# A change to a kernel

A Trainium2 kernel in raw Bass. Each change is traced through the code before it is run; then its result is given, and at the end why.

## The inputs

From the reference program:

~~~python
D_MODEL = 1024
BATCH = 1
SEQ = 512
DEPTH = 2
DEC_BATCH = 8
DEC_SEQ = 1
PAST_LEN = 256
PAGE_SIZE = 128
N_META = 16
D_MIX = D_MODEL
HEAD_DIM = 64
D_A = D_MIX // 2
N_HEADS_A = D_A // HEAD_DIM
ROPE_THETA = 500000.0
N_IDX_HEADS = 8
D_IDX = 32
TOPK_MAX = 256
Q_BLOCK = 128
D_B = D_MIX // 4
POOL_WINDOWS = (2, 4, 8, 16)
N_POOL_GROUPS = 4
POOL_GROUP = D_B // N_POOL_GROUPS
POOL_STATE = 16 - 1
D_C = D_MIX - D_A - D_B
CONV_WIDTH = 31
CONV_STATE = CONV_WIDTH - 1
EPS = 1e-6
IN_SPLITS = (D_A, D_A, D_A, D_A, N_IDX_HEADS * D_IDX, N_IDX_HEADS, D_IDX, D_B, D_B, D_C, D_C, D_C)
N_IN = 4 * D_A + N_IDX_HEADS * D_IDX + N_IDX_HEADS + D_IDX + 2 * D_B + 3 * D_C
kernel_name = 'hybrid_dsa_pool_conformer_step'
_drawn_inputs = setup_inputs
def setup_inputs(seed: int = 0) -> dict:
    key = jax.random.key(seed)
    ks = jax.random.split(key, 20)
    n_pages = PAST_LEN // PAGE_SIZE
    n_used = DEC_BATCH * n_pages
    n_phys = n_used + n_used // 4
    f32 = jnp.float32
    nrm = lambda k, shape, s: jax.random.normal(k, shape, f32) * s
    page_table = jax.random.permutation(ks[0], n_phys)[:n_used].reshape(DEC_BATCH, n_pages).astype(jnp.int32)
    return {
        'x_prompt': nrm(ks[1], (BATCH, SEQ, D_MODEL), 1.0),
        'x_sample': nrm(ks[2], (DEC_BATCH, DEC_SEQ, D_MODEL), 1.0),
        'cache_k': nrm(ks[3], (DEPTH, n_phys, PAGE_SIZE, N_HEADS_A, HEAD_DIM), 1.0),
        'cache_v': nrm(ks[4], (DEPTH, n_phys, PAGE_SIZE, N_HEADS_A, HEAD_DIM), 1.0),
        'cache_kidx': nrm(ks[5], (DEPTH, n_phys, PAGE_SIZE, D_IDX), 1.0),
        'state_pool': nrm(ks[6], (DEPTH, DEC_BATCH, POOL_STATE, D_B), 1.0),
        'state_conv': nrm(ks[7], (DEPTH, DEC_BATCH, CONV_STATE, D_C), 1.0),
        'page_table': page_table,
        'meta_tokens': nrm(ks[8], (N_META, D_MODEL), 1.0),
        'norm_g': 1.0 + nrm(ks[9], (DEPTH, D_MODEL), 0.02),
        'w_in': nrm(ks[10], (DEPTH, D_MODEL, N_IN), D_MODEL ** -0.5),
        'q_norm_g': 1.0 + nrm(ks[11], (DEPTH, HEAD_DIM), 0.02),
        'k_norm_g': 1.0 + nrm(ks[12], (DEPTH, HEAD_DIM), 0.02),
        'pool_w': nrm(ks[13], (DEPTH, N_POOL_GROUPS, POOL_GROUP, POOL_GROUP), POOL_GROUP ** -0.5),
        'pool_scale': 1.0 + nrm(ks[14], (DEPTH, D_B), 0.02),
        'conv_w': nrm(ks[15], (DEPTH, CONV_WIDTH, D_C), CONV_WIDTH ** -0.5),
        'conv_b': nrm(ks[16], (DEPTH, D_C), 0.02),
        'conv_norm_g': 1.0 + nrm(ks[17], (DEPTH, D_C), 0.02),
        'conv_norm_b': nrm(ks[18], (DEPTH, D_C), 0.02),
        'w_out': nrm(ks[19], (DEPTH, D_MIX, D_MODEL), D_MIX ** -0.5),
    }
def setup_inputs(seed=0):
    import zlib
    import numpy as np
    out = dict(_drawn_inputs(seed))
    spreads = {}
    factors = {'q_norm_g': 8.0,
     'k_norm_g': 3.055,
     'pool_scale': 5.687,
     'conv_b': 5.561,
     'conv_norm_g': 7.799,
     'conv_norm_b': 16.023}
    for name, (base, spread) in spreads.items():
        noise = np.random.default_rng([zlib.crc32(name.encode()), seed]).standard_normal(out[name].shape)
        drawn = base * np.exp(spread * noise) if base else spread * noise
        out[name] = __import__('jax').numpy.asarray(drawn.astype(out[name].dtype))
    for name, factor in factors.items():
        out[name] = (out[name] * factor).astype(out[name].dtype)
    return out
~~~

## The kernel

This version passes the check below. Parts that the changes do not touch are left out, as marked.

~~~python
from contextlib import ExitStack
import numpy as np
import concourse.bass as bass
from concourse import mybir
F32 = mybir.dt.float32
F32R = mybir.dt.float32r
I32 = mybir.dt.int32
ALU = mybir.AluOpType
ACT = mybir.ActivationFunctionType
AX = mybir.AxisListType
D_MODEL, SEQ, N_META, DEPTH = 1024, 512, 16, 2
N_SAMPLE, PAST, PAGE = 8, 256, 128
# ... lines 13 to 19 left out
POOL_STATE, CONV_STATE, CONV_W = 15, 30, 31
D_B = D_C = 256
NTOK = SEQ + N_META
TOK = NTOK + N_SAMPLE
HALF = TOK // 2
KC = D_MODEL // 128
START = [0, 16, 144, 272, 400]
ROWS = [16, 128, 128, 128, 128]
NT = len(START)
XCOL = [0, 24, 152, 280, 408]
ROWS_P = [N_SAMPLE + N_META, 128, 128, 128, 128]
XT = N_SAMPLE + TOK
SKIP = [N_SAMPLE, 0, 0, 0, 0]
MAXR = 128
SR = 128
WIDTH = [START[i] + ROWS[i] for i in range(NT)]
LN_ROWS = [128, 128, 128, 128, TOK - 512]
SENT = (-TOPK_P) % 8
# ... lines 38 to 42 left out
GROUPS = [("cv", C_CV, 256, 4), ("cg", C_CV + 256, 256, 4), ("idx", C_I, 296, 2), ("k", C_K, 512, 2), ("q", C_Q, 512, 2),
          ("v", C_V, 512, 2), ("ub", C_UB, 256, 4), ("gb", C_GB, 256, 4), ("gc", C_GC, 256, 4), ("ga0", C_GA, 256, 4),
          ("ga1", C_GA + 256, 256, 4)]
G = {name: g for g, (name, _, _, _) in enumerate(GROUPS)}
SLOTS_OF = [KC // per for _, _, _, per in GROUPS]
FIRST = [sum(SLOTS_OF[:g]) for g in range(len(GROUPS) + 1)]
LOADS = [(g, q) for g in range(len(GROUPS)) for q in range(SLOTS_OF[g])] + [(len(GROUPS) + g, q) for g in range(2) for q in range(2)]
# ... lines 50 to 55 left out
NTH = [1 + sum(1 for x in range(AHEAD, m) if slot(x) == slot(m)) for m in range(len(LOADS))]
REST_ON_POOL = [FIRST[G["q"]], FIRST[G["q"]] + 1, FIRST[G["v"]], FIRST[G["v"]] + 1] + list(range(FIRST[G["ub"]], FIRST[-1]))
PIPE = 5
def plan():
# ... lines 60 to 62 left out
    steps = [[] for _ in range(NT * HEADS + PIPE)]
# ... lines 64 to 72 left out
    for i in range(NT):
        steps[8 * i + 9].append(("meta", i, 0))
        steps[8 * i + 12].append(("turn", i, 0))
    return steps
PLAN = plan()
OUT_PART = [(0, HALF), (HALF, START[4]), (START[4], TOK)]
CONV_ORDER = [("conv", m, h) for m, h in ((0, 0), (1, 0), (0, 1), (1, 1), (2, 0), (2, 1), (3, 0), (3, 1))]
EARLY = (CONV_ORDER
         + [("idx", i, 0) for i in range(NT)]
         + [(n, i, 0) for n in ("k", "q", "v") for i in range(NT)])
UNITS = EARLY + [u for step in PLAN for u in step] + [("out", m, 2) for m in range(KC)]
NUM = {u: n for n, u in enumerate(UNITS)}
ON_ACT = ("idx", "k", "v", "q", "lnrow", "meta", "turn")
LAST_UNIT = [("conv", 1, 1), ("conv", 3, 1), ("idx", 4, 0), ("k", 4, 0), ("q", 4, 0), ("v", 4, 0), ("ub", 1, 1), ("ub", 3, 1),
             ("gc", 1, 1), ("ga", 1, 1), ("ga", 3, 1)]
OUT_UNITS = [("out", m, h) for h in range(3) for m in range(KC)]
Y_SPANS = [(XCOL[i], 128) for i in range(1, NT)] + [(0 + TOK, N_SAMPLE)]
Y_TURNS = [(0, 0), (0, 1), (1, 0), (1, 1), (2, 0), (2, 1), (3, 0), (4, 0), (3, 1), (4, 1)]
Y_NEEDS = [4, 8, 12, 16, 12, 16, 20, 20, 24, 24]
Y_AFTER = [0, 0, 1, 1, 2, 2, 5, 5, 7, 7]
# ... lines 93 to 98 stand in the diff
K_END = K_SUM + 4
ACC_END = len(PIECES) + 4
GATES = [(u, {"ub": 2, "gc": 6, "ga": 0}[u[0]] + u[1]) for step in PLAN for u in step
         if u[0] in ("gc", "ga") or u[0] == "ub" and u[1] >= 2]
GATE_OF = {u: g for g, (u, _) in enumerate(GATES)}
IX_K, IX_Q = 4, 4
PAIRED = sum(1 for i, _ in ITEMS if WIDTH[i] <= 512)
HIGH_AT = {1: 22, 2: 23, 3: 24, 4: 25, 7: 26, 8: 27, 13: 28, 14: 29}
REST_J = (3, 7)
TAPS_IDX, TAPS_K, TAPS_Q = 8, (3, 3, 3, 3, 3), (2, 2, 2, 1, 1)
NO_ROUND = (9, 10, 12, 16, 18)
EARLY_STEPS, EARLY_REST = 28, 5
CONV_END, PD_END, LN_END = 2 * CONV_W + 6, 14, 7
SD = {"isc": 3, "logit_in": 29, "negmax": 31, "etp": 34}
PV_STEPS, PV_KEEP, PV_SUM = (37, 39, 41, 43), (40, 43), 44
SX = {"pool_diff": 9, "pool_diff2": 10, "ln_diag": 12, "ln_mul": 16, "ln_tanh": 17, "pages": 18, "swish": 20, "index": 26,
      "index_turn": 27, "topk": 28, "logits": 32, "exp": 33, "norm": 34, "turn": 35, "keep": 36, "pv": 37, "ahead": 41, "gate": 44}
def constants():
    c = np.zeros((128, K_END), np.float32)
    c[:, :128] = np.eye(128)
    for i in range(NT):
        pos = np.full(128, float(PAST), np.float32)
        pos[SKIP[i]:ROWS_P[i]] = START[i] + np.arange(ROWS[i])
# ... lines 122 to 145 left out
    def did(self, ins):
        ins.then_inc(self.sem, self.step)
        self.n += self.step
        return ins
    def at(self, n):
        return self.sem, self.base + n
    def next_layer(self):
        self.base, self.n = self.base + self.n, 0
def program(nc, a, o):
    ctx = ExitStack()
    with ctx:
# ... lines 157 to 187 left out
        bias = sb("bias", 128, NT - 1, SENT + NTOK)
# ... lines 189 to 193 left out
        kz = sb("kz", 128, 3, 512)
        ksq = sb("ksq", 128, 2, 512)
        gam = sb("gam", 128, 2, 64)
        uext = sb("uext", 128, 2, CONV_STATE + NTOK)
        uxs = sb("uxs", 128, 2, N_SAMPLE, CONV_W)
        bufA = sb("bufA", 128, 2, 552)
        bufB = sb("bufB", 128, 2, 552)
        cc = sb("cc", 128, 2, TOK)
        ubx = sb("ubx", 128, 2, POOL_STATE + NTOK)
# ... lines 203 to 205 left out
        rel = sb("rel", 128, 2, 552)
# ... lines 207 to 214 left out
        cc_rows = cc[0:8, :, :].rearrange("p a b -> p (a b)")
# ... lines 216 to 220 left out
        pT = uext[:, :, :].rearrange("p a b -> p (a b)")[:, 0:2 * (NT - 1) * MAXR].rearrange("p (a b) -> p a b", a=2)
        ixp = bufB[:, 1, 0:512]
        smp = kz[:, 0, :]
# ... lines 224 to 233 left out
        conv_new = kz[:, 1, :]
        pool_new = kz[:, 2, :]
# ... lines 236 to 253 left out
        e8 = small[0:8, 134:142]
        etp = small[0:64, 142:150]
        snw = small[0:8, 150:158]
        m8s = small[0:8, 158:166]
        isc = small[:, 166:182]
# ... lines 259 to 264 stand in the diff
            xin += [flat_t[:, 0:D_MODEL], flat_t[:, D_MODEL:2 * D_MODEL]]
        yout = [W[:, x // 2, :, :].rearrange("p k n -> p (k n)")[:, D_MODEL * (x % 2):D_MODEL * (x % 2) + D_MODEL] for x in range(4)]
        yout.append(bias[:, 0:2, :].rearrange("p a n -> p (a n)")[:, 0:D_MODEL])
        sqt = bufB[:, :, 552 - HALF:552]
        def w_raw(m, ring=W):
            g, _ = LOADS[m]
            _, _, n, per = GROUPS[g]
# ... lines 272 to 274 left out
        def w_high(m, ring=W):
            g, _ = LOADS[m]
            _, _, n, per = GROUPS[g]
# ... lines 278 to 287 left out
        pin = kz[:, 0, 0:DEPTH * 128].rearrange("p (l n) -> p l n", l=DEPTH)
        pcw = kz[:, 1, 0:DEPTH * 256].rearrange("p (l n) -> p l n", l=DEPTH)
# ... lines 290 to 295 left out
        def first_sync(sp):
            x = a["x_prompt"][0]
            def x_load(i):
                if i == 0:
                    pre_x[0].did(sp.dma_start(xin[0][0:N_SAMPLE, :], a["x_sample"].rearrange("b t d -> (b t) d")))
                    pre_x[0].did(sp.dma_start(xin[0][N_SAMPLE:N_SAMPLE + N_META, :], a["meta_tokens"]))
                else:
                    pre_x[i].did(sp.dma_start(xin[i][0:128, :], x[128 * (i - 1):128 * i, :]))
            def first_w(m):
                _, c0, n, per = GROUPS[0]
# ... lines 306 to 314 left out
            pre_table.did(sp.dma_start(table[:, :], a["page_table"].rearrange("b n -> (b n)").unsqueeze(0)))
# ... lines 316 to 320 left out
        def first_turn(pe, i):
            pe.wait_ge(*pre_x[i].at(32 if i == 0 else 16))
            for g in range(2):
# ... lines 324 to 326 left out
                for j in range(4):
                    m = pe.transpose(A[:, n % 4, SR * j:SR * j + ROWS_P[i]],
                                     xin[i][0:ROWS_P[i], 128 * (4 * g + j):128 * (4 * g + j) + 128],
                                     ident[0:ROWS_P[i], 0:ROWS_P[i]])
                pre_turned.did(m)
        def first_tensor(pe):
# ... lines 333 to 336 left out
            for l in range(DEPTH):
                pe.transpose(R[:, l, 0:16], pin[0:16, l, :], ident[0:16, 0:16])
                for m in range(2):
                    t = pe.transpose(R[:, l, 16 + 31 * m:47 + 31 * m], pcw[0:CONV_W, l, 128 * m:128 * m + 128],
# ... lines 341 to 346 left out
        def first_vector(dve):
            def x_rest(i):
                for g in range(2):
                    src, part, again = x_piece(i, g)
# ... lines 351 to 366 left out
        def first_scalar(act):
# ... lines 368 to 370 left out
            pre_params.did(act.dma_start(pcw[0:CONV_W, :, :], a["conv_w"].rearrange("l j c -> j l c")))
            def x_high(i):
                for g in range(2):
                    src, part, again = x_piece(i, g)
                    act.wait_ge(*pre_turned.at(2 * i + g + 1))
                    if i == 0:
                        act.activation(x_hi[again], src[:, :, 0:N_SAMPLE], ACT.Copy)
                    pre_hi.did(act.activation(x_hi[part], src, ACT.Copy))
# ... lines 379 to 388 left out
            for i in range(NT):
                r = ROWS_P[i]
# ... lines 391 to 402 left out
        stats_s, var_s, rinv_s, diag_s, row_t, row_s = (stage(n) for n in (
            "sumsq_done", "var_done", "rinv_done", "diag_done", "row_turned", "row_kept"))
        rope_s, idxz_s, idxt_s, idxk_s = stage("idx_rope"), stage("idx_ready"), stage("idx_turned"), stage("idx_kept")
        ix_s, rel_s, acc_s, tk_s = stage("idx_dots"), stage("idx_relu"), stage("idx_acc"), stage("topk_step")
# ... lines 407 to 409 left out
        tanh_s, cv_s, conv_s = stage("tanh_done"), stage("conv_in_ready"), stage("conv_tap")
# ... lines 411 to 434 left out
        def wait_evac(eng, u):
            s, n = ev_of[u]
            eng.wait_ge(*s.at(n))
        def wait_loaded(eng, m):
            eng.wait_ge(*w_in_s[slot(m)].at(16 * NTH[m]))
        def wait_split(eng, l, m):
            on_pool = sum(1 for x in REST_ON_POOL if x <= m)
            if m < AHEAD:
                eng.wait_ge(*(next_lo.at(0) if l else pre_w_lo.at(4 * m + 4)))
                return
            if m in REST_ON_POOL:
                eng.wait_ge(*lo2_s.at(on_pool))
# ... lines 447 to 453 stand in the diff
        next_w, next_hi, next_lo = queue("next_w_loaded"), stage("next_w_high"), stage("next_w_rest")
        xd_s, sqr_s, sa_s, xn_s = stage("sample_x_again"), stage("residual_square"), stage("residual_sumsq"), stage("last_x")
        yt_s, yk_s, yd_s, y_out = stage("y_turned"), stage("y_kept_act"), stage("y_kept_dve"), queue("y_stored")
        NUM_D = {u: n for u, (s, n) in ev_of.items() if s is evD}
# ... lines 458 to 463 left out
        def w_source(l, m):
            g, q = LOADS[m]
            _, c0, n, per = GROUPS[g]
            return a["w_in"][l].rearrange("(k p) n -> p k n", p=128)[:, per * q:per * q + per, c0:c0 + n]
        def sync_layer(sp, l):
# ... lines 469 to 473 left out
            def w_load(m):
                g, q = LOADS[m]
                if BEFORE[m] is not None:
# ... lines 477 to 479 left out
                    else:
                        sp.wait_ge(*free_s.at(sum(1 for x in LOADS[:BEFORE[m] + 1] if x[0] < len(GROUPS) and x[1] < SLOTS_OF[x[0]] - 1)))
                if g < len(GROUPS):
                    src, dst = w_source(l, m), w_raw(m)
                else:
                    src = dr(l, "w_out").rearrange("a (k p) n -> p (a k) n", p=128)[:, 4 * q:4 * q + 4, 512 * (g - len(GROUPS)):][:, :, 0:512]
                    dst = W[:, slot(m), :, :]
                w_in_s[slot(m)].did(sp.dma_start(dst, src))
            def kv_load(n):
# ... lines 489 to 494 left out
                src = a[name][l:l + 1, bass.ds(pages[page], 1)].rearrange("a b p h d -> (a b p) (h d)")
                kv_s[n % 4].did(sp.dma_start(KV[:, n % 4, :], src))
            def store(dst, src):
                store_s.did(sp.dma_start(dst, src))
            def w_first():
                for m in range(AHEAD, 6):
                    if l and m < 4:
                        sp.wait_ge(*unit_s.at(NUM["out", 3, 2] + 1 - len(UNITS)))
# ... lines 503 to 511 left out
            gam_s.did(sp.dma_start(gam[:, 0, :], dr(l, "k_norm_g").broadcast_to([128, HD])))
            gam_s.did(sp.dma_start(gam[:, 1, :], dr(l, "q_norm_g").broadcast_to([128, HD])))
# ... lines 514 to 517 left out
            store(dr(l, "new_conv_sample")[:, :, 0:CONV_STATE - 1, :], dr(l, "state_conv")[:, :, 1:CONV_STATE, :])
# ... lines 519 to 587 left out
            sp.wait_ge(*acc_s.at(ACC_END))
            sp.wait_ge(*kqt_s.at(2 * NT))
            wbc_s.did(sp.dma_start(wbc.rearrange("p (b h) -> p b h", b=8), z_dram[:, 384:392].unsqueeze(0).broadcast_to([128, 8, 8])))
            sp.wait_ge(*pd_s.at(PD_END))
# ... lines 592 to 600 left out
            for b in range(6):
                if b == 5:
                    sp.wait_ge(*ln_s.at(LN_END))
# ... lines 604 to 627 left out
        def pool_layer(pool, l):
# ... lines 629 to 692 left out
            pool.wait_ge(*cv_s.at(4))
# ... lines 694 to 712 left out
            pool.wait_ge(*pd_s.at(PD_END))
# ... lines 714 to 728 left out
            if l + 1 < DEPTH:
                for q, (_, m, h) in enumerate(OUT_UNITS):
                    pool.wait_ge(*sqr_s.at(q + 1))
                    lo, hi = OUT_PART[h]
                    part = row[:, N_SAMPLE + lo:N_SAMPLE + hi]
                    if m:
                        sa_s.did(pool.tensor_tensor(part, part, sqt[:, m % 2, 0:hi - lo], ALU.add))
                        pool.wait_ge(*sa_s.at(sa_s.n))
                sa_s.did(pool.tensor_copy(row[:, 0:N_SAMPLE], row[:, TOK:XT]))
        def scalar_layer(act, l):
            prm, prm_h = params[:, l, :], prm_half[:, l, :]
            def copy(out, in_, scale=1.0):
                return act.activation(out, in_, ACT.Copy, scale=scale)
            def high(m):
# ... lines 743 to 745 left out
                for j in range(per):
                    gain = prm[:, per * q + j:per * q + j + 1]
# ... lines 748 to 758 left out
            def idx_evac(i):
                r, k = ROWS_P[i], bank(("idx", i, 0))
                wait_unit(act, ("idx", i, 0))
                copy(zi[0:r, i, 0:256], R[0:r, k, 0:256], rinv[0:r, i:i + 1])
                copy(zi[0:r, i, 256:288], R[0:r, k, 264:296], rinv[0:r, i:i + 1])
                evA.did(copy(zi[0:r, i, 384:392], R[0:r, k, 256:264], rinv[0:r, i:i + 1]))
            act.wait_ge(*row_t.at(1))
            row_s.did(copy(row[:, 0:START[4]], A[:, 2, N_SAMPLE:XCOL[4]]))
            row_s.did(copy(row[:, NTOK:TOK], A[:, 2, 0:N_SAMPLE]))
            row_s.did(copy(row[:, START[4]:NTOK], A[:, 3, 16:16 + SR]))
            def half_tanh(c):
                wait_evac(act, ("conv", 2 + c, 1))
# ... lines 771 to 774 left out
            st_k.did(copy(uxs[:, :, :, 0:CONV_STATE], A[:, 0, 0:480].rearrange("p (c b j) -> p c b j", c=2, b=8)))
# ... lines 776 to 785 left out
            for i in range(NT):
                act.wait_ge(*idxt_s.at(i + 1))
                idxk_s.did(copy(qkT[:, :, START[i]:START[i] + ROWS[i]],
                                A[:, i % 2, 0:384].rearrange("p (c t) -> p c t", c=3)[:, :, SKIP[i]:ROWS_P[i]]))
            def kq_evac(n):
                w, i = divmod(n, NT)
                u, r = (("k", "q")[w], i, 0), ROWS_P[i]
# ... lines 793 to 801 left out
                copy(kz[0:r, n % 3, :], R[0:r, bank(u), :], rinv[0:r, i:i + 1])
                if n >= 2:
                    act.wait_ge(*kss_s.at(n - 1))
                evA.did(act.activation(ksq[0:r, n % 2, :], R[0:r, bank(u), :], ACT.Square, scale=rinv[0:r, i:i + 1]))
            def kq_keep(n):
# ... lines 807 to 819 stand in the diff
            p = 0
            for i in range(NT):
                for _ in range(IX_K):
                    relu(p)
                    p += 1
# ... lines 825 to 833 left out
            for i in range(NT):
                for _ in range(IX_Q):
# ... lines 836 to 845 left out
            for i in range(NT):
                wait_unit(act, ("v", i, 0))
                evA.did(copy(V[0:ROWS_P[i], i, :], R[0:ROWS_P[i], bank(("v", i, 0)), :], rinv[0:ROWS_P[i], i:i + 1]))
# ... lines 849 to 862 left out
            def square(u):
                if l + 1 < DEPTH:
                    _, m, h = u
                    q, (lo, hi) = OUT_UNITS.index(u), OUT_PART[h]
# ... lines 867 to 869 left out
                    dst = sqt[:, m % 2, 0:hi - lo] if m else row[:, N_SAMPLE + lo:N_SAMPLE + hi]
                    sqr_s.did(act.activation(dst, gt[:, m % 2, 0:hi - lo], ACT.Square))
            def y_keep(n):
                t, g = Y_TURNS[n]
                act.wait_ge(*yt_s.at(n + 1))
                yk_s.did(copy(yout[t][0:Y_SPANS[t][1], 512 * g:512 * g + 512], R[0:Y_SPANS[t][1], 2 + n % 2, :]))
            new_state(conv_new, CONV_STATE, 1)
            for n in range(len(ITEMS) + PIPE):
                if n < len(ITEMS):
                    i, h = ITEMS[n]
                    r, w = ROWS[i], WIDTH[i]
# ... lines 881 to 886 left out
                    to = pm[0:r, i % 2, N_META * h:N_META * h + N_META]
                    if i:
                        act.activation(to, sb_scores[0:r, n % 2, 0:N_META], ACT.Exp, bias=mn[0:r, n % 2:n % 2 + 1], scale=-1.0)
                        to = rel[0:r, n % 2, 0:w]
# ... lines 891 to 923 left out
                for u in PLAN[n]:
# ... lines 925 to 929 left out
                    if u[0] == "lnrow":
                        wait_unit(act, u)
                        lo, hi = ((0, 512), (512, TOK))[u[2]]
# ... lines 933 to 952 left out
        def tensor_layer(pe, l):
            def turn(out, in_, k):
                return pe.transpose(out, in_, ident[0:k, 0:k])
# ... lines 956 to 986 left out
            def unit_fm(u, name, col):
                k, g = open_unit(u), G[name]
                toks = slice(N_SAMPLE + HALF * u[2], N_SAMPLE + HALF * u[2] + HALF)
                for kc, hi, lo, more in chunks(g):
                    out, cols = R[:, k, 0:HALF], slice(col, col + 128)
                    pe.matmul(out, hi[:, cols], x_hi[:, kc, toks], start=(kc == 0), stop=False)
                    pe.matmul(out, hi[:, cols], x_lo[:, kc, toks], start=False, stop=False)
# ... lines 994 to 997 left out
            def unit_out(u):
                k = open_unit(u)
                lo, hi = OUT_PART[u[2]]
                for kc in range(KC):
                    x = LOAD_OF[len(GROUPS) + u[1] // 4, kc // 4]
                    wait_loaded(pe, x)
                    m = pe.matmul(R[:, k, 0:hi - lo], W[:, slot(x), kc % 4, 128 * (u[1] % 4):128 * (u[1] % 4) + 128],
                                  yT[:, kc, lo:hi], start=(kc == 0), stop=(kc == KC - 1))
# ... lines 1006 to 1012 left out
            unit_fm(("conv", 0, 0), "cv", 0)
# ... lines 1014 to 1016 left out
            unit_fm(("conv", 1, 0), "cv", 128)
            x_ready(1)
            unit_fm(("conv", 0, 1), "cv", 0)
# ... lines 1020 to 1024 left out
            unit_fm(("conv", 1, 1), "cv", 128)
            def spread(src, stage):
                for i in range(NT):
                    r = ROWS_P[i]
# ... lines 1029 to 1036 left out
            for c in range(2):
                for g in range(2):
                    m = turn(A[:, 0, 240 * c + 120 * g:240 * c + 120 * g + 120], st_in[0:120, g, 128 * c:128 * c + 128], 120)
            st_t.did(m)
            for c in range(2):
                m = turn(A[:, 1, 120 * c:120 * c + 120], stp_in[0:120, 128 * c:128 * c + 128], 120)
            st_t.did(m)
            for m in (2, 3):
                for h in range(2):
                    unit_fm(("conv", m, h), "cg", 128 * (m % 2))
# ... lines 1047 to 1051 left out
            for i in range(NT):
                pe.wait_ge(*idxz_s.at(i + 1))
                if i >= 2:
                    pe.wait_ge(*idxk_s.at(i - 1))
                for j in range(3):
                    m = turn(A[:, i % 2, 128 * j:128 * j + ROWS_P[i]], zi[0:ROWS_P[i], i, 128 * j:128 * j + 128], ROWS_P[i])
                idxt_s.did(m)
            def kq_turn(n):
# ... lines 1060 to 1077 stand in the diff
                    ix_s.did(pe.matmul(A[0:ROWS[i], p % 2, 0:hi - lo], qkT[b:b + 32, h // 4, START[i]:START[i] + ROWS[i]],
                                       qkT[b:b + 32, 2, lo:hi], start=True, stop=True))
            p = 0
            for i in range(NT):
                unit_tm(("k", i, 0), "k", 4 * i)
# ... lines 1083 to 1089 left out
                if i < 2:
                    kq_turn(8 + i)
            def new_state(ext, rows, s, last):
                for c in range(2):
                    turn(A[0:rows, 3, 128 * c:128 * c + 128], ext[:, c, NTOK:NTOK + rows], 128)
# ... lines 1095 to 1105 stand in the diff
                k = 2 if w > 512 else 2 + n % 2
                lhs = qT[b:b + 64, h // 2, START[i]:START[i] + r]
                m = pe.matmul(R[0:r, k, 0:min(w, 512)], lhs, kT[b:b + 64, h // 2, 0:min(w, 512)], start=True, stop=True)
                if w > 512:
                    m = pe.matmul(R[0:r, k + 1, 0:w - 512], lhs, kT[b:b + 64, h // 2, 512:w], start=True, stop=True)
                S_s.did(m)
            def turn_probs(n):
# ... lines 1113 to 1116 left out
                for j in range(i):
                    m = turn(A[:, n % 2, MAXR * j:MAXR * (j + 1)], rel[:, n % 2, N_META + MAXR * j:N_META + MAXR * (j + 1)], MAXR)
                T_s.did(m)
            def turn_meta(i):
# ... lines 1121 to 1123 left out
                m = turn(R[:, k, 0:ROWS[i]], pm[0:ROWS[i], i % 2, :], ROWS[i])
# ... lines 1125 to 1134 left out
            def weigh_meta(i):
# ... lines 1136 to 1138 left out
                MV_s.did(pe.matmul(A[0:ROWS[i], 2, :], pmT[:, i % 2, 0:ROWS[i]], Vm[:, :], start=(i == 0), stop=True, skip_group_check=True))
            def unit(u):
# ... lines 1141 to 1149 left out
                elif kind == "mean":
                    if h == 0:
                        pe.wait_ge(*conv_s.at(CONV_END))
                    k = open_unit(u)
                    for c in range(2):
                        x = pe.matmul(R[:, k, 0:HALF], ones[:], cc[:, c, HALF * h:HALF * h + HALF], start=(c == 0), stop=(c == 1))
                    unit_s.did(x)
                elif kind == "lnsum":
                    k = open_unit(u)
                    pe.wait_ge(*lnsq_s.at(1))
                    for i in range(NT):
                        for c in range(2):
                            x = pe.matmul(R[0:LN_ROWS[i], k, i:i + 1], qkT[:, c, 128 * i:128 * i + LN_ROWS[i]], ones[:, 0:1],
                                          start=(c == 0), stop=(c == 1))
                    unit_s.did(x)
                elif kind == "lnrow":
                    k = open_unit(u)
                    pe.wait_ge(*lnd_s.at(NT))
                    for i in (range(4), range(4, NT))[h]:
                        r = LN_ROWS[i]
                        lo = 128 * (i % 4)
                        x = pe.matmul(R[:, k, lo:lo + r], ones[0:r, :], ln_dg[0:r, 128 * i:128 * i + r], start=True, stop=True)
                    unit_s.did(x)
                elif kind == "pool":
# ... lines 1174 to 1176 left out
                    unit_s.did(pe.matmul(R[:, k, 0:HALF], pwb[:, m, :], bufA[:, m, lo:lo + HALF], start=True, stop=True))
                elif kind == "turn":
# ... lines 1179 to 1215 left out
            for n in range(len(ITEMS) + PIPE):
# ... lines 1217 to 1252 left out
                if n == 31:
                    pe.wait_ge(*y_s.at(1))
                    pe.wait_ge(*ln_s.at(LN_END))
                    wait_evac(pe, ("pool", 1, 1))
                for u in PLAN[n]:
                    if u[0] not in ("turn", "meta"):
# ... lines 1259 to 1267 left out
                for u in PLAN[n]:
                    if u[0] == "turn":
# ... lines 1270 to 1278 left out
        def vector_layer(dve, l):
            def stt(out, a0, s, a1, op0=ALU.mult, op1=ALU.mult):
                return dve.scalar_tensor_tensor(out=out, in0=a0, scalar=s, in1=a1, op0=op0, op1=op1)
            prm, prm_h = params[:, l, :], prm_half[:, l, :]
            def rest(m):
# ... lines 1284 to 1286 left out
                for j in range(per):
                    x = stt(w_raw(m, W_r)[:, j, :], w_raw(m)[:, j, :], prm[:, per * q + j:per * q + j + 1],
                            w_high(m, W_r)[:, j, :].bitcast(F32), ALU.mult, ALU.subtract)
                lo_s.did(x)
            if l:
                dve.wait_ge(*stats_s.at(1))
                var_s.did(dve.tensor_scalar(ssum[0:SR, 0:NT], A[0:SR, 3, 0:NT], 1.0 / D_MODEL, EPS, ALU.mult, ALU.add))
            else:
                dve.wait_ge(*pre_sq.at(NT))
                var_s.did(dve.tensor_scalar(ssum[0:SR, 0:NT], ssum[0:SR, 0:NT], 1.0 / D_MODEL, EPS, ALU.mult, ALU.add))
                dve.wait_ge(*pre_const.at(16))
            dve.wait_ge(*rinv_s.at(1))
            for i in range(NT):
                r = ROWS_P[i]
# ... lines 1301 to 1303 left out
            dve.wait_ge(*row_s.at(3))
# ... lines 1305 to 1308 left out
            def conv_in(c):
                dve.wait_ge(*tanh_s.at(c + 1))
                cv_s.did(stt(uext[:, c, CONV_STATE:CONV_STATE + NTOK], bufB[:, c, 0:NTOK], 1.0, bufA[:, c, 0:NTOK], ALU.add))
                cv_s.did(stt(uxs[:, c, :, CONV_STATE], bufB[:, c, NTOK:TOK], 1.0, bufA[:, c, NTOK:TOK], ALU.add))
            def kq_sum(n):
                w, i = divmod(n, NT)
                r = ROWS_P[i]
# ... lines 1316 to 1318 left out
                kss_s.did(dve.reduce_sum(kss[0:r, n % 2, :], ksq[0:r, n % 2, :].rearrange("p (h d) -> p h d", h=HEADS), AX.X))
                dve.wait_ge(*kss_s.at(n + 1))
                kq_mid.did(dve.tensor_scalar(kss[0:r, n % 2, :], kss[0:r, n % 2, :], 1.0 / HD, EPS, ALU.mult, ALU.add))
            def area(i, lo=0, hi=None):
                hi = SENT + WIDTH[i] if hi is None else hi
                return bias[0:ROWS[i], i - 1, lo:hi]
            last = {}
            def gather(p):
                i, h, lo, hi = PIECES[p]
# ... lines 1328 to 1334 stand in the diff
                    dve.wait_ge(*acc_s.at(last[i, lo]))
                    acc_s.did(stt(dst, src, w, dst, ALU.mult, ALU.add))
                last[i, lo] = acc_s.n
            def causal(i, s):
                d = area(i, SENT + START[i], SENT + WIDTH[i])
                s.did(dve.tensor_tensor(d, d, tri[0:ROWS[i], 0:ROWS[i]], ALU.add))
# ... lines 1341 to 1343 left out
            def select(i):
                k, best = steps_of[i], m8[0:ROWS[i], slot_of[i], :]
# ... lines 1346 to 1366 left out
            def late(n):
                if n < EARLY_REST:
                    select(2)
                    select(3)
                if n not in NO_ROUND:
                    select(4)
                    if n < EARLY_REST:
# ... lines 1374 to 1395 stand in the diff
                wait_unit(dve, u)
                src = R[:, bank(u), 0:HALF]
                if m < 2:
                    evD.did(stt(bufA[:, m, tok(h)], src, 0.5, row[:, tok(h)]))
                else:
                    evD.did(dve.tensor_tensor(bufB[:, m - 2, tok(h)], src, row[:, tok(h)], ALU.mult))
# ... lines 1402 to 1407 left out
            for j in range(TAPS_IDX):
                tap(j)
                if j == REST_J[0]:
                    rest(8)
                    rest(9)
                if j == REST_J[1]:
                    rest(10)
# ... lines 1415 to 1434 stand in the diff
            rest(18)
            rest(19)
            assert j == CONV_W and p == len(PIECES) and acc_s.n == ACC_END
            for c in range(2):
                taps = prm[:, 16 + CONV_W * c:16 + CONV_W * (c + 1)].unsqueeze(1).broadcast_to([128, N_SAMPLE, CONV_W])
                tmp = gt[:, c, 0:N_SAMPLE * CONV_W].rearrange("p (b j) -> p b j", b=N_SAMPLE)
                conv_s.did(dve.tensor_tensor(tmp, uxs[:, c, :, :], taps, ALU.mult))
            select(1)
            select(2)
            for c in range(2):
                tmp = gt[:, c, 0:N_SAMPLE * CONV_W].rearrange("p (b j) -> p b j", b=N_SAMPLE)
                dve.wait_ge(*conv_s.at(2 * CONV_W + 1 + c))
                conv_s.did(dve.reduce_sum(wsum[:, c, :], tmp, AX.X))
            select(1)
            select(2)
            for c in range(2):
                dve.wait_ge(*conv_s.at(2 * CONV_W + 3 + c))
                conv_s.did(dve.tensor_scalar(cc[:, c, NTOK:TOK], wsum[:, c, :], prm[:, 10 + c:11 + c], None, ALU.add))
            for _ in range(EARLY_STEPS):
                select(1)
                select(2)
                select(3)
            def gate(g):
                u = GATES[g]
                dve.wait_ge(*gt_s.at(g + 1))
                dst = yT[:, u[1], tok(u[0][2])]
                gate_s.did(stt(dst, gt[:, g % 2, :], 1.0, dst, ALU.add))
            def gate_in(u, ch):
                wait_unit(dve, u)
                evD.did(dve.tensor_tensor(yT[:, ch, tok(u[2])], R[:, bank(u), 0:HALF], row[:, tok(u[2])], ALU.mult))
            def take(u):
                kind, m, h = u
                src = R[:, bank(u), 0:HALF]
                if u in GATE_OF:
                    gate_in(u, GATES[GATE_OF[u]][1])
                elif kind == "ub":
                    wait_unit(dve, u)
                    if h == 0:
                        evD.did(dve.tensor_tensor(ubx[:, m, POOL_STATE:POOL_STATE + HALF], src, row[:, tok(0)], ALU.mult))
                    else:
                        k = NTOK - HALF
                        dve.tensor_tensor(ubx[:, m, POOL_STATE + HALF:POOL_STATE + NTOK], src[:, 0:k], row[:, HALF:NTOK], ALU.mult)
                        evD.did(dve.tensor_tensor(ubs[:, m, :, POOL_STATE], src[:, k:HALF], row[:, NTOK:TOK], ALU.mult))
                elif kind == "mean":
                    wait_unit(dve, u)
                    dve.wait_ge(*conv_s.at(conv_s.n))
                    evD.did(stt(cc[:, :, tok(h)], src.unsqueeze(1).broadcast_to([128, 2, HALF]), -1.0 / D_C,
                                cc[:, :, tok(h)], ALU.mult, ALU.add))
                elif kind == "lnsum":
                    wait_unit(dve, u)
                    dve.tensor_scalar(lnv[:, 0:4], R[:, bank(u), 0:4], 1.0 / D_C, EPS, ALU.mult, ALU.add)
                    r = LN_ROWS[4]
                    evD.did(dve.tensor_scalar(lnv[0:r, 4:5], R[0:r, bank(u), 4:5], 1.0 / D_C, EPS, ALU.mult, ALU.add))
                elif kind == "pool":
                    wait_unit(dve, u)
                    dst = yT[:, 4 + m, tok(h)]
                    evD.did(stt(dst, src, prm_h[:, m:m + 1], dst))
                elif kind == "out":
                    wait_unit(dve, u)
                    lo, hi = OUT_PART[h]
                    src = R[:, bank(u), 0:hi - lo]
                    part = (slice(None), m, slice(N_SAMPLE + lo, N_SAMPLE + hi))
                    new = gt[:, m % 2, 0:hi - lo]
                    q = OUT_UNITS.index(u)
                    if l + 1 == DEPTH:
                        if q >= 2:
                            dve.wait_ge(*xn_s.at(q - 1))
                        evD.did(dve.tensor_tensor(new, src, x_hi[part].bitcast(F32), ALU.add))
                        wait_evac(dve, u)
                        xn_s.did(dve.tensor_tensor(x_end[part], new, x_lo[part].bitcast(F32), ALU.add))
# ... lines 1505 to 1508 left out
                    evD.did(dve.tensor_tensor(new, src, x_hi[part].bitcast(F32), ALU.add))
                    wait_evac(dve, u)
                    res_s.did(dve.tensor_tensor(new, new, x_lo[part].bitcast(F32), ALU.add))
# ... lines 1512 to 1515 left out
            def pool_differences(k):
                dve.wait_ge(*ps_s.at(4))
                first = slice(POOL_STATE, 2 * POOL_STATE)
                rest = slice(2 * POOL_STATE, POOL_STATE + NTOK)
                for half, src in [((slice(0, 64), bufA), (slice(64, 128), bufB))[k]]:
                    cnt = cst[half, K_CNT:K_CNT + 32].rearrange("p (c t) -> p c t", c=2)[:, :, 0:POOL_STATE]
                    pd_s.did(dve.tensor_tensor(bufA[half, :, first], src[half, :, first], cnt, ALU.mult))
                    for c in range(2):
                        pd_s.did(stt(bufA[half, c, rest], src[half, c, rest], cst[half, K_WIN + c:K_WIN + c + 1],
                                     ubx[half, c, rest], ALU.mult, ALU.subtract))
                    dve.wait_ge(*pd_s.at(pd_s.n - 2))
                    pd_s.did(dve.tensor_tensor(bufA[half, :, first], bufA[half, :, first], ubx[half, :, first], ALU.subtract))
# ... lines 1528 to 1567 left out
            dve.wait_ge(*acc_s.at(ACC_END))
            for n in range(len(ITEMS) + PIPE + 1):
# ... lines 1570 to 1590 left out
                if n == SX["ln_diag"]:
                    dve.wait_ge(*lnp_s.at(2))
                    dve.wait_ge(*pd_s.at(PD_END))
# ... lines 1594 to 1663 left out
                if n >= 10 and (n - 10) % 8 == 0:
# ... lines 1665 to 1669 left out
                    if i:
                        wait_unit(dve, ("turn", i - 1, 0))
# ... lines 1672 to 1674 left out
                for at, tile, lo, hi in ((30, 2, 0, HALF), (38, 3, HALF, START[4]), (45, 4, START[4], NTOK)):
                    if n == at:
                        wait_evac(dve, ("turn", tile, 0))
# ... lines 1678 to 1731 left out
~~~

## The check

Each version is built for the chip and then run in the instruction-level simulator with its race detector on. The run must end, and the outputs must be finite and agree with the reference within bounds. A version can fail by a data race, a semaphore race, a deadlock, NaN or inf, wrong values, a read of memory that it has not written, or a refusal by the build. The simulator fills memory that was never written with NaN and refuses most reads of bytes that still belong to an earlier tile.

## Change 1, to the kernel above

~~~diff
--- before.py
+++ after.py
@@ -93,6 +93,7 @@
 PIECES = [(i, h, a, b) for pair in ((1, 2), (3, 4)) for two in range(0, IH, 2) for i in pair
           for a, b in ([(0, WIDTH[i])] if WIDTH[i] <= 512 else [(0, WIDTH[i] // 2), (WIDTH[i] // 2, WIDTH[i])])
           for h in (two, two + 1)]
+IX_1 = sum(1 for q in PIECES if q[0] <= 2)
 ITEMS = [(i, h) for i in range(NT) for h in range(HEADS)]
 K_ID, K_ROT, K_CNT, K_WIN, K_E, K_ET, K_TRI = 0, 128, 128 + 48 * NT, 160 + 48 * NT, 162 + 48 * NT, 226 + 48 * NT, 234 + 48 * NT
 K_OWN, K_SUM = K_TRI + MAXR, K_TRI + MAXR + HEADS
@@ -259,6 +260,7 @@
         diag = ksq[:, :, :].rearrange("p a b -> p (a b)")[:, 0:NT * SR].rearrange("p (a b) -> p a b", a=NT)
         R = ps("R", 128, 4, 512)
         A = ps("A", 128, 4, 512)
+        taps_at = A[:, :, :].rearrange("p k n -> p (k n)")[:, 4 * 512 - 2 * NTOK:].rearrange("p (c n) -> p c n", c=2)
         xin = [V[:, 0:2, :].rearrange("p a n -> p (a n)")]
         for t in (kT, qT):
             flat_t = t[:, :, :].rearrange("p c n -> p (c n)")
@@ -447,7 +449,7 @@
             else:
                 eng.wait_ge(*lo_s.at(m + 1 - AHEAD - on_pool))
         def bank(u):
-            return (NUM[u] + 2) % 4 if NUM[u] < len(EARLY) else NUM[u] % 2
+            return (NUM[u] + 2) % 4 if u[0] == "conv" else NUM[u] % 2
         def wait_unit(eng, u):
             eng.wait_ge(*unit_s.at(NUM[u] + 1))
         assert DEPTH == 2
@@ -807,13 +809,11 @@
                 i, dst = n % NT, (kT, qT)[n // NT]
                 act.wait_ge(*kqt_s.at(n + 1))
                 kqk_s.did(copy(dst[:, :, START[i]:START[i] + ROWS[i]],
-                               A[:, 2 + n % 2, :].rearrange("p (c t) -> p c t", c=4)[:, :, SKIP[i]:ROWS_P[i]]))
+                               R[:, 2 + n % 2, :].rearrange("p (c t) -> p c t", c=4)[:, :, SKIP[i]:ROWS_P[i]]))
             def relu(p):
                 i, h, lo, hi = PIECES[p]
                 act.wait_ge(*ix_s.at(p + 1))
-                if p >= 2:
-                    act.wait_ge(*acc_s.at(p - 1 if p - 1 <= 16 else p + 1))
-                rel_s.did(act.activation(rel[0:ROWS[i], p % 2, 0:hi - lo], A[0:ROWS[i], p % 2, 0:hi - lo], ACT.Relu,
+                rel_s.did(act.activation(A[0:ROWS[i], p % 2, 0:hi - lo], A[0:ROWS[i], p % 2, 0:hi - lo], ACT.Relu,
                                          scale=1.0 / 16))
             high(10)
             high(11)
@@ -1060,18 +1060,16 @@
                 i = n % NT
                 r = ROWS_P[i]
                 pe.wait_ge(*kz_s.at(n + 1))
-                if n < 2:
-                    pe.wait_ge(*row_s.at(3))
-                else:
+                if n >= 2:
                     pe.wait_ge(*kqk_s.at(n - 1))
                 for j in range(4):
-                    m = turn(A[:, 2 + n % 2, 128 * j:128 * j + r], kz[0:r, n % 3, 128 * j:128 * j + 128], r)
+                    m = turn(R[:, 2 + n % 2, 128 * j:128 * j + r], kz[0:r, n % 3, 128 * j:128 * j + 128], r)
                 kqt_s.did(m)
             def dots(first):
                 if first == 0:
                     pe.wait_ge(*idxk_s.at(NT))
                 else:
-                    pe.wait_ge(*rel_s.at(first))
+                    pe.wait_ge(*acc_s.at(first if first <= IX_1 else first + 2))
                 for p in (first, first + 1):
                     i, h, lo, hi = PIECES[p]
                     b = 32 * (h % 4)
@@ -1095,11 +1093,9 @@
                     m = turn(A[0:8, 3, 256 + 128 * c:384 + 128 * c], s[:, c, :, last], 128)
                 nst_t.did(m)
             pe.wait_ge(*kqk_s.at(2 * NT))
-            pe.wait_ge(*cv_s.at(4))
+            pe.wait_ge(*conv_s.at(2 * CONV_W))
             new_state(uext, CONV_STATE, uxs, CONV_STATE)
             pe.wait_ge(*rel_s.at(len(PIECES)))
-            for k in (2, 3):
-                wait_evac(pe, [u for u in EARLY if bank(u) == k][-1])
             def scores(n):
                 i, h = ITEMS[n]
                 r, w, b = ROWS[i], WIDTH[i], 64 * (h % 2)
@@ -1328,7 +1324,7 @@
                 dve.wait_ge(*rel_s.at(p + 1))
                 dst = area(i, SENT + lo, SENT + hi)
                 w = zi[0:ROWS[i], i, 384 + h:385 + h]
-                src = rel[0:ROWS[i], p % 2, 0:hi - lo]
+                src = A[0:ROWS[i], p % 2, 0:hi - lo]
                 if h == 0:
                     acc_s.did(dve.tensor_scalar(dst, src, w, None, ALU.mult))
                 else:
@@ -1374,22 +1370,22 @@
                         select(2)
                         select(3)
                     select(4)
-            n1 = sum(1 for q in PIECES if q[0] <= 2)
             def piece(p):
                 gather(p)
-                if p in (n1 - 1, len(PIECES) - 1):
+                if p in (IX_1 - 1, len(PIECES) - 1):
                     dve.wait_ge(*acc_s.at(acc_s.n))
-                    for i in (1, 2) if p == n1 - 1 else (3, 4):
+                    for i in (1, 2) if p == IX_1 - 1 else (3, 4):
                         causal(i, acc_s)
             def tap(j):
                 for c in range(2):
                     w = prm[:, 16 + CONV_W * c + j:17 + CONV_W * c + j]
                     if j == 0:
                         dve.wait_ge(*cv_s.at(2 * c + 2))
-                        conv_s.did(dve.tensor_scalar(cc[:, c, 0:NTOK], uext[:, c, 0:NTOK], w, prm[:, 10 + c:11 + c], ALU.mult, ALU.add))
+                        conv_s.did(dve.tensor_scalar(taps_at[:, c, :], uext[:, c, 0:NTOK], w, prm[:, 10 + c:11 + c], ALU.mult, ALU.add))
                     else:
                         dve.wait_ge(*conv_s.at(2 * j + c - 1))
-                        conv_s.did(stt(cc[:, c, 0:NTOK], uext[:, c, j:j + NTOK], w, cc[:, c, 0:NTOK], ALU.mult, ALU.add))
+                        out = taps_at[:, c, :] if j < CONV_W - 1 else cc[:, c, 0:NTOK]
+                        conv_s.did(stt(out, uext[:, c, j:j + NTOK], w, taps_at[:, c, :], ALU.mult, ALU.add))
             p = 0
             for u in CONV_ORDER:
                 _, m, h = u
@@ -1415,20 +1411,22 @@
                     rest(11)
             j = TAPS_IDX
             for i in range(NT):
-                for x in range(IX_K):
+                for x in range(0, IX_K, 2):
                     piece(p)
-                    p += 1
-                    if x < TAPS_K[i]:
+                    piece(p + 1)
+                    p += 2
+                    for _ in range(TAPS_K[i] // 2 if x else (TAPS_K[i] + 1) // 2):
                         tap(j)
                         j += 1
                 kq_sum(i)
             rest(14)
             rest(15)
             for i in range(NT):
-                for x in range(IX_Q):
+                for x in range(0, IX_Q, 2):
                     piece(p)
-                    p += 1
-                    if x < TAPS_Q[i]:
+                    piece(p + 1)
+                    p += 2
+                    for _ in range(TAPS_Q[i] // 2 if x else (TAPS_Q[i] + 1) // 2):
                         tap(j)
                         j += 1
                 kq_sum(NT + i)
~~~

### Trace

1. The diff, in order.
- `IX_1` is hoisted: the number of pieces with `i <= 2`.
- `taps_at` is new: the last 2*528 = 1056 columns of PSUM tensor `A`.
- `bank(u)`: only conv units rotate over four R banks. The idx, k, q and v units now use `NUM[u] % 2`.
- `kq_keep` and `kq_turn` move from A banks 2/3 to R banks 2/3. The `row_s` wait goes.
- `relu` writes in place in A and loses its `acc_s` wait. `gather` reads A.
- `dots` waits on `acc_s` instead of `rel_s`.
- Before `new_state`, `conv_s.at(2 * CONV_W)` replaces `cv_s.at(4)`, and the two `wait_evac` calls on R banks 2/3 go.
- Taps accumulate in `taps_at`; the last tap writes `cc`.
- Pieces run in pairs, with taps after each pair.

2. Counts. WIDTH is [16, 144, 272, 400, 528]. Tiles 1 to 3 give 8 pieces each and tile 4 gives 16 (two halves of 264), so 40. IX_1 = 16. The piece loops consume 5*4 + 5*4 = 40. Taps in the k loop: TAPS_K = 3 gives 2 then 1, in total 15. In the q loop, 2 gives 1+1 and 1 gives 1+0, in total 8. With the first 8 this is 31 = CONV_W, so the assert holds.

3. Does `dots` wait for the right gathers? dots(2) waits acc 2, meaning pieces 0 and 1 are read. dots(16) waits acc 16, meaning pieces 14 and 15 are done. The two causal adds raise acc to 18, and dots(18) waits 20 = 18 + pieces 16 and 17. dots(38) waits 40, meaning pieces 36 and 37. ACC_END = 44 still holds. The count is exact, and the bank that relu overwrites was filled by the same `ix_s` value it waits for, so dropping its acc wait is covered.

4. Can the new wait form a cycle? `unit_tm(("k", i, 0), "k", 4 * i)` appears to carry dots(4i) and dots(4i+2), though its body is left out. dots(4i+2) needs pieces 4i and 4i+1. DVE reaches those after kq_sum(i-1), which needs k unit i-1, already issued by PE. ACT runs its four relus before the evacuation of unit i. The paired piece order matches. No cycle is visible.

5. R banks. Conv units 0..7 take banks 2,3,0,1,2,3,0,1. Units idx 8..12 take 0,1,0,1,0, and k starts at 13 in bank 1. `open_unit` is left out; presumably it waits for the previous user by `bank`. kq_turn(0) writes R bank 2, last used by conv unit 4. It waits `kz_s.at(1)`, whose data come from ACT's k evacuation. ACT issued that after `half_tanh`, which waits on evacuation of ("conv", 3, 1), later on DVE than units 4 and 5. So those reads are finished. Later turns wait `kqk_s.at(n - 1)`. Scores in banks 2/3 come after `kqk_s.at(2 * NT)`, which covers both removed `wait_evac` calls, since no early unit after conv sits there.

6. Operand rules. A tap reads `uext` (SBUF) and `taps_at` (PSUM): one PSUM tensor input, fp32 output. `gather` reads A and the SBUF area. In-place relu on ScalarE in PSUM with fp32 is legal. Tap 0 writes all 528 columns of each c before tap 1 reads them, through `conv_s.at(2 * j + c - 1)`: tap 1, c=0 waits 1, and c=1 waits 2.

7. Earlier users of A. The row copies read A banks 2/3; DVE waits `row_s.at(3)` before its conv evacuations, hence before tap 0. At the end, `new_state` writes A bank 3 only after conv_s 62 = 2*31, the last read of `taps_at`. That wait needs DVE to finish all pieces, whose dots appear to be issued earlier. Moving the write of `cc` later still precedes the sample sums and the mean, which waits CONV_END = 68.

8. Where exactly does `taps_at` lie? It starts at 2048 - 1056 = column 992. Bank 1 is columns 512..1023. So c=0 covers 992..1519: the last 32 columns of bank 1 (480..511) and 496 columns of bank 2. c=1 covers 1520..2047, in banks 2 and 3. The largest piece in bank 1 is 400 columns, and index turns take 384, so bytes never overlap. The bank is shared, however.

9. Is that sharing ordered? Take the k loop, i=1. DVE does piece(4) and piece(5), acc reaches 6, then issues tap(j) twice. PE's dots(6) is released by `pe.wait_ge(*acc_s.at(first ...))` with first = 6. Its p=7 matmul writes `A[0:ROWS[i], 1, 0:hi - lo]`, bank 1. At the same time the c=0 tap reads and writes bank 1, columns 480..511, on all four quadrants. Neither waits for the other: the tap waits only on `conv_s`, the matmul only on `acc_s` and earlier. ACT's `relu(7)` then reads and writes bank 1 on `ix_s` alone, also beside the taps.

10. Earlier in the layer, the same question applies to `turn(A[:, i % 2, ...])` of the index for i=1 and 3, and ACT's idxk copies. They wait `idxz_s` and `idxk_s`, not `conv_s`, while DVE runs its first eight taps. Again nothing orders them in bank 1.

11. Does disjointness of columns rescue it? The Trainium skill, on PSUM, states that two engines in one bank and quadrant at once raise a collision even at disjoint columns, that colliding reads return wrong data and engine writes are mostly dropped, and that the guard must be by bank × quadrant. The matmul's `start=True` clears only written bits, which DVE neither reads nor needs, so that part is harmless. The collision stands.

12. Weighing. Counts, semaphore values, R bank handover and operand legality close. The open fault is the 32-column spill of `taps_at` into A bank 1, used without order by PE and ACT during nearly every tap pair. It would show first as an unordered PSUM bank conflict. The doubt is whether the detector compares by bank or by bytes; by bytes alone the version would likely pass. The forecast is a PSUM bank conflict.

Verdict before the run: it fails with a data race (chance of passing: 40 in 100).

### Result

The version failed with a data race.

~~~text
PsumBankConflict: PSUM bank conflict (core 0): PE WRITE(A) and the earlier DVE WRITE(A) both use PSUM bank 5, partitions 0-31, and nothing orders them: the earlier instruction is DVE instruction #70 and engine PE is only synchronized with DVE instructions through #53.
Prior Instruction I-4317 : DVE TensorScalarPtr wait:S[conv_tap]>=7 out=[dt.float32@A_set+992:[[2048, 128], [1, 528]]] in=[dt.float32@uext_set+4:[[1116, 128], [1, 528]], dt.float32@params_set+20:[[156, 128], [1, 1]], dt.float32@A_set+992:[[2048, 128], [1, 528]]] op0=AluOpType.mult reverse0=False op1=AluOpType.add reverse1=False apply_transpose=False is_tensor_scalar_addr=False is_scalar_tensor_tensor=True is_tensor_tensor_scan=False negate_second_output=False  update:S[conv_tap]++1
Current Instruction I-2209 :  PE Matmult wait:S[idx_ready]>=2 out=[dt.float32@A_set+512:[[2048, 128], [1, 128]]] in=[dt.float32@cst_set:[[614, 128], [1, 128]], dt.float32@zi_set+392:[[1960, 128], [1, 128]]] start_tensor_calc=True stop_tensor_calc=True is_transpose=True tile_size=(128, 128) tile_position=(0, 0) 
~~~

## Trying a fix

Steps 8 to 10 found this: `taps_at` starts at column 992, so tap 3 of channel 0, at `A_set+992` with `conv_tap` 7, touches PSUM bank 5, `A` bank 1. The index transpose at `A_set+512` waits only `idx_ready` 2. The accumulators must stay off `A` banks 0 and 1; 1056 columns exceed banks 2 and 3, so channel 1 keeps PSUM and channel 0 uses `cc`.

~~~diff
--- before.py
+++ after.py
@@ -261,5 +261,5 @@
         R = ps("R", 128, 4, 512)
         A = ps("A", 128, 4, 512)
-        taps_at = A[:, :, :].rearrange("p k n -> p (k n)")[:, 4 * 512 - 2 * NTOK:].rearrange("p (c n) -> p c n", c=2)
+        taps_at = (cc[:, 0, 0:NTOK], A[:, :, :].rearrange("p k n -> p (k n)")[:, 2 * 512:2 * 512 + NTOK])
         xin = [V[:, 0:2, :].rearrange("p a n -> p (a n)")]
         for t in (kT, qT):
@@ -1382,9 +1382,9 @@
                     if j == 0:
                         dve.wait_ge(*cv_s.at(2 * c + 2))
-                        conv_s.did(dve.tensor_scalar(taps_at[:, c, :], uext[:, c, 0:NTOK], w, prm[:, 10 + c:11 + c], ALU.mult, ALU.add))
+                        conv_s.did(dve.tensor_scalar(taps_at[c], uext[:, c, 0:NTOK], w, prm[:, 10 + c:11 + c], ALU.mult, ALU.add))
                     else:
                         dve.wait_ge(*conv_s.at(2 * j + c - 1))
-                        out = taps_at[:, c, :] if j < CONV_W - 1 else cc[:, c, 0:NTOK]
-                        conv_s.did(stt(out, uext[:, c, j:j + NTOK], w, taps_at[:, c, :], ALU.mult, ALU.add))
+                        out = taps_at[c] if j < CONV_W - 1 else cc[:, c, 0:NTOK]
+                        conv_s.did(stt(out, uext[:, c, j:j + NTOK], w, taps_at[c], ALU.mult, ALU.add))
             p = 0
             for u in CONV_ORDER:
~~~

Channel 1 now covers columns 1024 to 1551, wholly in `A` banks 2 and 3, and channel 0 returns to its earlier place in `cc`. The taps thus share no bank with the index transposes, dots or `relu`. Instruction and `conv_s` counts stay the same. The remaining risk is a second conflict behind the first, in the left-out `open_unit` or in later users of `A` banks 0 and 1. A pass is more likely than not. Chance of passing: 77 in 100.

The patched version passed the check.

The run confirms the cure in the simulator; the version was not run on a chip. Banks 2 and 3 now hold channel 1 alone, with no order added. Given up: PSUM accumulation for channel 0, in all taps but the last. Each channel's last 16 columns alone could have gone to `cc`, at the price of more instructions. In the try's cause, "tap 3 of channel 0" is false: 2j - 1 = 7 gives j = 4.

## Why change 1 failed

The rule that decides is to guard PSUM by bank and quadrant, not by bytes; the checker applies it, and the Trainium skill on PSUM states it. Before the change the taps accumulated in SBUF `cc`, so no PSUM bank was involved and no wait between them and the index transposes was needed.

On a chip the skill gives a collision error, wrong reads and dropped writes even at disjoint columns, if the accesses coincide.

The trace in hindsight. Step 8 decided it with the spill of 32 columns, and step 10 named the very pair reported; step 9 adds dots and relu of odd pieces, a second exposure of the same spill, which the patched version lacks because channel 1 stays in banks 2 and 3 and channel 0 is in `cc`.

Step 10 is false in "They wait `idxz_s` and `idxk_s`": the i=1 turn waits on `idxz_s` alone, `idxk_s` enters from i=2, and ACT's copies wait on `idxt_s`. The finding survives.

Step 7 is false in "That wait needs DVE to finish all pieces": the last tap follows pieces 36 and 37 and precedes 38 and 39. The wait still covers the last read of `taps_at`.

The other counts hold on recount: 40 pieces, `IX_1` 16, 31 taps. Step 12's doubt is settled: between two engines in PSUM the detector compares bank and quadrant, not bytes. Steps 4 and 5 leaned on left-out bodies, `unit_tm` and `open_unit`.

To carry over. When an accumulator moves from SBUF into PSUM, divide its first and last column by the 512-column bank size, and check every other engine that uses the same quadrants of a bank touched for a wait, even where the columns are disjoint.
